# Earlier modulation-unit schedule and PE clock-keeping matmuls before the tail of the first projection group

A Trainium2 kernel in raw Bass, reviewed for correctness before it was run.

## The reference

~~~python
import jax, jax.numpy as jnp
from jax import lax
import numpy as np
D_MODEL = 2048
BATCH = 1
SEQ = 256
DEPTH = 2
CTX_LEN = 256
GRID_W = 64
HEAD_DIM = 128
N_HEADS = (D_MODEL // 2) // HEAD_DIM
N_KV_HEADS = N_HEADS // 4
GQA_GROUP = N_HEADS // N_KV_HEADS
Q_WIDTH = N_HEADS * HEAD_DIM
KV_WIDTH = N_KV_HEADS * HEAD_DIM
N_FOURIER_GROUPS = 4
FOURIER_WIDTH = D_MODEL // 2
FOURIER_GROUP_DIM = FOURIER_WIDTH // N_FOURIER_GROUPS
EVEN_IN_WIDTH = FOURIER_WIDTH + Q_WIDTH + 2 * KV_WIDTH
EVEN_MIX_WIDTH = FOURIER_WIDTH + Q_WIDTH
WINDOW = 128
BLOCK = 128
ATTN_SCALE = HEAD_DIM ** -0.5
ROPE_THETA = 10000.0
ROPE_AXIS_DIM = HEAD_DIM // 2
CONV_WIDTH = 3
CONV_DIM = D_MODEL
D_FF = 4 * D_MODEL
N_MOD = 6
NORM_EPS = 1e-6
NEG_INF = -1e30
kernel_name = "hybrid_fourier_swa_shortconv_dit"
def rmsnorm(t, gain):
    tf = t.astype(jnp.float32)
    tf = tf * lax.rsqrt(jnp.mean(tf * tf, axis=-1, keepdims=True) + NORM_EPS)
    return tf.astype(t.dtype) * gain
def modulate(t, gain, shift, scale):
    return rmsnorm(t, gain) * (1 + scale) + shift
def axial_rope_tables(n_tok):
    rows = n_tok // GRID_W
    row = jnp.repeat(jnp.arange(rows, dtype=jnp.float32), GRID_W)
    col = jnp.tile(jnp.arange(GRID_W, dtype=jnp.float32), rows)
    inv_freq = ROPE_THETA ** (-jnp.arange(0, ROPE_AXIS_DIM, 2, dtype=jnp.float32) / ROPE_AXIS_DIM)
    ang = jnp.stack([row[:, None] * inv_freq, col[:, None] * inv_freq], axis=1)
    return jnp.cos(ang), jnp.sin(ang)
def apply_axial_rope(t, cos, sin):
    b, n, h, _ = t.shape
    tf = t.astype(jnp.float32).reshape(b, n, h, 2, 2, ROPE_AXIS_DIM // 2)
    t1, t2 = tf[..., 0, :], tf[..., 1, :]
    cs, sn = cos[None, :, None], sin[None, :, None]
    out = jnp.stack([t1 * cs - t2 * sn, t2 * cs + t1 * sn], axis=-2)
    return out.reshape(b, n, h, HEAD_DIM).astype(t.dtype)
def to_heads(t, n_heads):
    return t.reshape(t.shape[0], t.shape[1], n_heads, HEAD_DIM)
def fourier_mix(u):
    b, n, _ = u.shape
    ug = u.astype(jnp.float32).reshape(b, n, N_FOURIER_GROUPS, FOURIER_GROUP_DIM)
    y = jnp.fft.fft2(ug, axes=(1, 3)).real * (n * FOURIER_GROUP_DIM) ** -0.5
    return y.reshape(b, n, FOURIER_WIDTH).astype(u.dtype)
def sink_logits(sink):
    return sink.astype(jnp.float32).reshape(N_KV_HEADS, GQA_GROUP, 1, 1)
def sink_softmax(scores, sink_l):
    m = sink_l
    for s in scores:
        m = jnp.maximum(m, s.max(axis=-1, keepdims=True))
    exps = [jnp.exp(s - m) for s in scores]
    den = jnp.exp(sink_l - m)
    for e in exps:
        den = den + e.sum(axis=-1, keepdims=True)
    return [e / den for e in exps]
def band_blocks(t):
    b, n = t.shape[:2]
    tb = t.reshape(b, n // BLOCK, BLOCK, N_KV_HEADS, HEAD_DIM)
    tp = jnp.pad(tb, ((0, 0), (1, 1), (0, 0), (0, 0), (0, 0)))
    return jnp.concatenate([tp[:, :-2], tp[:, 1:-1], tp[:, 2:]], axis=2)
def window_attention(q, k, v, k_ctx, v_ctx, sink):
    b, n = q.shape[:2]
    nb = n // BLOCK
    qb = q.reshape(b, nb, BLOCK, N_KV_HEADS, GQA_GROUP, HEAD_DIM)
    kb, vb = band_blocks(k), band_blocks(v)
    s_loc = jnp.einsum('bnqkgd,bnskd->bnkgqs', qb, kb, preferred_element_type=jnp.float32) * ATTN_SCALE
    s_ctx = jnp.einsum('bnqkgd,bckd->bnkgqc', qb, k_ctx, preferred_element_type=jnp.float32) * ATTN_SCALE
    qi = jnp.arange(BLOCK)[:, None]
    kj = jnp.arange(3 * BLOCK)[None, :]
    kpos = (jnp.arange(nb)[:, None, None] - 1) * BLOCK + kj
    valid = (jnp.abs(kj - BLOCK - qi) <= WINDOW) & (kpos >= 0) & (kpos < n)
    s_loc = jnp.where(valid[None, :, None, None], s_loc, NEG_INF)
    p_loc, p_ctx = sink_softmax([s_loc, s_ctx], sink_logits(sink))
    o = (jnp.einsum('bnkgqs,bnskd->bnqkgd', p_loc.astype(v.dtype), vb)
         + jnp.einsum('bnkgqc,bckd->bnqkgd', p_ctx.astype(v.dtype), v_ctx))
    return o.reshape(b, n, Q_WIDTH)
def context_attention(q_c, k_c, v_c, sink):
    b, m = q_c.shape[:2]
    qg = q_c.reshape(b, m, N_KV_HEADS, GQA_GROUP, HEAD_DIM)
    s = jnp.einsum('bqkgd,bckd->bkgqc', qg, k_c, preferred_element_type=jnp.float32) * ATTN_SCALE
    (p,) = sink_softmax([s], sink_logits(sink))
    o = jnp.einsum('bkgqc,bckd->bqkgd', p.astype(v_c.dtype), v_c)
    return o.reshape(b, m, Q_WIDTH)
def split_even(p):
    return jnp.split(p, [FOURIER_WIDTH, FOURIER_WIDTH + Q_WIDTH, FOURIER_WIDTH + Q_WIDTH + KV_WIDTH], axis=-1)
def short_conv_mix(u, w_in, conv_w, w_out):
    gb, gc, xv = jnp.split(u @ w_in, 3, axis=-1)
    z = gc * xv
    zp = jnp.pad(z, ((0, 0), (1, 1), (0, 0)))
    y = conv_w[0] * zp[:, :-2] + conv_w[1] * zp[:, 1:-1] + conv_w[2] * zp[:, 2:]
    return (gb * y) @ w_out
def sq_relu_mlp(u, w1, w2):
    return jnp.square(jax.nn.relu(u @ w1)) @ w2
def setup_inputs(seed: int = 0) -> dict:
    key = jax.random.key(seed)
    ks = jax.random.split(key, 16)
    n_att = (DEPTH + 1) // 2
    n_conv = DEPTH // 2
    def nrm(k, shape, fan_in):
        return jax.random.normal(k, shape, jnp.float32) * fan_in ** -0.5
    return {
        "x": jax.random.normal(ks[0], (BATCH, SEQ, D_MODEL), jnp.float32),
        "c": jax.random.normal(ks[1], (BATCH, D_MODEL), jnp.float32),
        "ctx": jax.random.normal(ks[2], (BATCH, CTX_LEN, D_MODEL), jnp.float32),
        "c_ctx": jax.random.normal(ks[3], (D_MODEL,), jnp.float32),
        "w_mod": nrm(ks[4], (DEPTH, D_MODEL, N_MOD * D_MODEL), D_MODEL),
        "b_mod": 0.01 * jax.random.normal(ks[5], (DEPTH, N_MOD * D_MODEL), jnp.float32),
        "norm_gains": 1.0 + 0.01 * jax.random.normal(ks[6], (DEPTH, 4, D_MODEL), jnp.float32),
        "att_w_in": nrm(ks[7], (n_att, D_MODEL, EVEN_IN_WIDTH), D_MODEL),
        "att_sink": jax.random.normal(ks[8], (n_att, N_HEADS), jnp.float32),
        "att_w_out": nrm(ks[9], (n_att, EVEN_MIX_WIDTH, D_MODEL), EVEN_MIX_WIDTH),
        "conv_w_in": nrm(ks[10], (n_conv, D_MODEL, 3 * CONV_DIM), D_MODEL),
        "conv_w": nrm(ks[11], (n_conv, CONV_WIDTH, CONV_DIM), CONV_WIDTH),
        "conv_w_out": nrm(ks[12], (n_conv, CONV_DIM, D_MODEL), CONV_DIM),
        "mlp_w1": nrm(ks[13], (DEPTH, D_MODEL, D_FF), D_MODEL),
        "mlp_w2": nrm(ks[14], (DEPTH, D_FF, D_MODEL), D_FF),
    }
def reference(x, c, ctx, c_ctx, w_mod, b_mod, norm_gains, att_w_in, att_sink, att_w_out,
              conv_w_in, conv_w, conv_w_out, mlp_w1, mlp_w2):
    n_tok = x.shape[1]
    cos, sin = axial_rope_tables(n_tok)
    silu_c = jax.nn.silu(c)
    silu_cc = jax.nn.silu(c_ctx)
    h_ctx = ctx
    for l in range(DEPTH):
        g = norm_gains[l]
        is_attn = l % 2 == 0
        ctx_update = any(j % 2 == 0 for j in range(l + 1, DEPTH))
        sh_m, sc_m, gt_m, sh_f, sc_f, gt_f = [t[:, None] for t in
                                              jnp.split(silu_c @ w_mod[l] + b_mod[l], N_MOD, axis=-1)]
        if is_attn or ctx_update:
            csh_m, csc_m, cgt_m, csh_f, csc_f, cgt_f = jnp.split(silu_cc @ w_mod[l] + b_mod[l], N_MOD, axis=-1)
        ux = modulate(x, g[0], sh_m, sc_m)
        if is_attn:
            a = l // 2
            w_in, w_out, sink = att_w_in[a], att_w_out[a], att_sink[a]
            uc = modulate(h_ctx, g[0], csh_m, csc_m)
            if ctx_update:
                f_c, q_c, k_c, v_c = split_even(uc @ w_in)
            else:
                k_c, v_c = jnp.split(uc @ w_in[:, FOURIER_WIDTH + Q_WIDTH:], 2, axis=-1)
            k_c, v_c = to_heads(k_c, N_KV_HEADS), to_heads(v_c, N_KV_HEADS)
            f_x, q_x, k_x, v_x = split_even(ux @ w_in)
            q_x = apply_axial_rope(to_heads(q_x, N_HEADS), cos, sin)
            k_x = apply_axial_rope(to_heads(k_x, N_KV_HEADS), cos, sin)
            v_x = to_heads(v_x, N_KV_HEADS)
            attn_x = window_attention(q_x, k_x, v_x, k_c, v_c, sink)
            mix_x = jnp.concatenate([fourier_mix(f_x), attn_x], axis=-1) @ w_out
            if ctx_update:
                attn_c = context_attention(to_heads(q_c, N_HEADS), k_c, v_c, sink)
                mix_c = jnp.concatenate([fourier_mix(f_c), attn_c], axis=-1) @ w_out
        else:
            m = l // 2
            mix_x = short_conv_mix(ux, conv_w_in[m], conv_w[m], conv_w_out[m])
            if ctx_update:
                mix_c = short_conv_mix(modulate(h_ctx, g[0], csh_m, csc_m), conv_w_in[m], conv_w[m], conv_w_out[m])
        x = x + gt_m * rmsnorm(mix_x, g[1])
        x = x + gt_f * rmsnorm(sq_relu_mlp(modulate(x, g[2], sh_f, sc_f), mlp_w1[l], mlp_w2[l]), g[3])
        if ctx_update:
            h_ctx = h_ctx + cgt_m * rmsnorm(mix_c, g[1])
            h_ctx = h_ctx + cgt_f * rmsnorm(sq_relu_mlp(modulate(h_ctx, g[2], csh_f, csc_f), mlp_w1[l], mlp_w2[l]), g[3])
    return x
_drawn_inputs = setup_inputs
def setup_inputs(seed=0):
    import zlib
    import numpy as np
    out = dict(_drawn_inputs(seed))
    spreads = {}
    factors = {'b_mod': 2.704, 'norm_gains': 3.884, 'att_sink': 8.0}
    for name, (base, spread) in spreads.items():
        noise = np.random.default_rng([zlib.crc32(name.encode()), seed]).standard_normal(out[name].shape)
        drawn = base * np.exp(spread * noise) if base else spread * noise
        out[name] = __import__('jax').numpy.asarray(drawn.astype(out[name].dtype))
    for name, factor in factors.items():
        out[name] = (out[name] * factor).astype(out[name].dtype)
    return out
~~~

## The kernel before

This version passed the check below.

Parts that the change does not touch are left out, as marked.

~~~python
from contextlib import ExitStack
import concourse.bass as bass
from concourse import mybir
F32 = mybir.dt.float32
F32R = mybir.dt.float32r
ALU = mybir.AluOpType
ACT = mybir.ActivationFunctionType
AX_X = mybir.AxisListType.X
RADD = bass.bass_isa.ReduceOp.add
P = 128
D = 2048
T = 256
KC = D // P
GW = 512
SLOTS = 4
CPS = 2
SL = KC // CPS
HEADS, KV_HEADS, HD = 8, 2, 128
GQA = HEADS // KV_HEADS
FG = 4
D_FF = 4 * D
SCALE = float(HD) ** -0.5
EPS_COL, SEL_COL, TAB_FIRST, TAB_W = 256, 258, 260, 2052
HALF = D // 2
UNIT = KC
START_SLABS = 4 * KC
START_F = 3 * KC
EARLY = 8
START_SLOTS = SLOTS + EARLY
PG_Q, PG_KV, PG_F, PG_WO = 0, 2, 3, 5
ATT_COLS = (1024, 1536, 2048, 0, 512)
PG_MLP = (9, 57)
PG_CONV, PG_CO = 41, 53
W_KV, W_F = 2 * SL, 3 * SL
def slab_of(pg):
    return SL * pg
UNITS = [(0, 4, 0), (0, 4, 1), (0, 3, 0), (0, 2, 0), (0, 2, 1), (0, 3, 1), (0, 5, 0),
         (1, 0, 0), (1, 0, 1), (1, 1, 0), (1, 1, 1), (1, 2, 0), (0, 5, 1), (1, 2, 1),
         (1, 3, 0), (1, 3, 1), (1, 4, 0), (1, 4, 1), (1, 5, 0), (1, 5, 1)]
MIX_UNITS = (2, 3)
LATE_UNIT, LATE_SLOTS = 4, 3
ACT_PAIRS = (1, 3, 5)
DVE_FIRST = 2
POOL_FIRST = 5
COLUMN_UNITS = (5, 17)
GATES = (3, 4, 6, 11, 12, 13, 18, 19)
U_WO, U_MLP0, U_CO, U_MLP1 = 5, 6, 17, 18
PAIRS = KC // 2
UNIT_AT = ((0,), (1,), (), (), (), (2,), (3,), ())
UNIT_EARLY = ((0, ((0,), (1,), (), (2,), (), (3,), (4,), ())), (5, ((0,), (1,), (), (2,), (), (3,), (4,), ())),
              (10, ((0,), (1,), (2,), (), (3,), (4,), (5,), ())), (16, ()))
def sums_before(pg):
    return 2 * pg - 1
def by_tokens(pg):
    return PG_F <= pg < PG_WO + 4 or PG_CO <= pg < PG_CO + 4 or any(
        pg0 <= pg < pg0 + 32 and (pg - pg0) % 8 >= 4 for pg0 in PG_MLP)
def copies_before(pg):
    return 2 * sum(1 for g in range(pg) if g != PG_KV and not by_tokens(g))
def halves_before(pg):
    return pg - (pg > PG_KV)
def pooled_before(un):
    if isinstance(un, int):
        return un - POOL_FIRST - sum(1 for c in COLUMN_UNITS if c < un)
    return un - (POOL_FIRST + 1)
def masks_before(un):
    return pooled_before(un) - sum(1 for g in GATES if POOL_FIRST <= g < un)
def first_slab(un):
    return (un - 3) * UNIT
def unit_col(u):
    l, v, h = UNITS[u]
    return l * 6 * KC + v * KC + h * (KC // 2)
def backbone_program(nc, x_in, c_in, ctx_in, c_ctx, w_mod, b_mod, gains, att_w_in, sink, att_w_out,
                     conv_w_in, conv_w, conv_w_out, mlp_w1, mlp_w2, tables, out):
    with ExitStack() as ctx:
        def sb(name, shape, dt=F32):
            return ctx.enter_context(nc.sbuf_tensor(name, shape, dt))
        def sem(name):
            return ctx.enter_context(nc.semaphore(name))
        x = sb("x", [P, 2, D])
        u = sb("u", [P, KC, 2 * T], F32R)
        with nc.sbuf_tensor("early", [P, EARLY, 1024], F32) as early:
            pass
        h = sb("h", [P, KC, 2 * T], F32R)
        y = sb("y", [P, KC, T])
        fq = sb("fq", [P, KC, T])
        raw = sb("raw", [P, SLOTS, 1024])
        whi = sb("whi", [P, SLOTS, 1024], F32R)
        wlo = sb("wlo", [P, SLOTS, 1024], F32R)
        mraw = sb("mraw", [P, 2, HALF])
        acc = sb("acc", [P, 2, HALF])
        red = sb("red", [P, HALF])
        kv = sb("kv", [P, D])
        tab = sb("tab", [P, TAB_W])
        tmp = [sb(f"tmp{i}", [P, 2, T]) for i in range(2)]
        diag = sb("diag", [P, 4, P])
        st = sb("st", [P, 64])
        junk = sb("junk", [P, GW])
        small = sb("small", [P, 400])
        vt = sb("vt", [P, 12 * KC])
        modc = sb("modc", [P, 2, 2 * KC])
        cs = sb("cs", [P, 2 * KC])
        sg = sb("sg", [P, 2 * KC])
        der = sb("der", [P, KC])
        t8 = sb("t8", [P, KC // 2])
        nsink = sb("nsink", [P, 2, HEADS])
        sinkr = sb("sinkr", [1, HEADS])
        sm = sb("sm", [P, 5, 2 * HEADS])
        ps = ctx.enter_context(nc.psum_tensor("ps", [P, 8, 512], F32))
        ident, ones = tab[:, 0:128], tab[:, 128:256]
        cosT, sinT = tab[:, 260:516], tab[:, 516:772]
        masks = (tab[:, 772:900], tab[:, 900:1028])
        dft = tab[:, 1028:2052].rearrange("p (k n) -> p k n", k=2)
        eps, sel = tab[:, EPS_COL:EPS_COL + 1], tab[:, SEL_COL:SEL_COL + 2]
        crs = junk[:, :].rearrange("p (k m) -> p k m", k=KC)
        cT, gT = small[:, 0:32], small[:, 32:160]
        bT, cwT = small[:, 160:352], small[:, 352:400]
        kT = kv[:, 0:1024].rearrange("p (k t) -> p k t", k=KV_HEADS)
        v = kv[:, 1024:2048].rearrange("p (k d) -> p k d", k=4)
        yf = y[:, :, :].rearrange("p c t -> p (c t)")
        ff = fq[:, :, :].rearrange("p c t -> p (c t)")
        qs = [y[:, 4 * i:4 * i + 2, :] for i in range(2)]
        qsw = [y[:, 4 * i + 2:4 * i + 4, :] for i in range(2)]
        fin = yf[:, 2048:4096].rearrange("p (a n) -> p a n", a=2)
        qh = fq[:, 0:8, :]
        prob = [yf[:, 512 * i:512 * i + 512] for i in range(2)]
        probT = [ff[:, 2048 + 1024 * i:3072 + 1024 * i].rearrange("p (k q) -> p k q", k=4) for i in range(2)]
        row = (red[:, :], acc[:, 1, :])
        mix_row = (red[:, :], ff[:, 0:HALF])
        late_sum = early[:, LATE_SLOTS, :]
        first_row = diag[:, 2, :]
        yt = yf.rearrange("p (a d) -> p a d", a=2)
        ucs = (tuple(yf[:, 1024 + GW * m:1024 + GW * (m + 1)] for m in range(2)),
               tuple(tmp[m][:, :, :].rearrange("p c t -> p (c t)") for m in range(2)))
        whole = [tmp[a][:, :, :].rearrange("p c t -> p (c t)") for a in range(2)]
        gate = (kv[:, :], ff[:, 0:D], kv[:, :], ff[:, 0:D])
        bias_row = tab[:, 1028:2052]
        sqj = [ff[:, 2048 + GW * i:2048 + GW * (i + 1)] for i in range(4)]
        mt = [fq[:, 8 + 2 * i:10 + 2 * i, :] for i in range(2)]
# ... lines 139 to 197 left out
        def right(slot, half):
            return ps[:, 4 * slot + 2 * half:4 * slot + 2 * half + 2, T:2 * T]
        def two_tiles(bank):
            return ps[:, bank, :].rearrange("p (c t) -> p c t", c=2)
        def row_of(pg, a):
            return ps[:, 4 * (pg % 2) + a, :]
# ... lines 204 to 209 left out
        def _(sp):
            def rows(t):
                return t.rearrange("(c p) -> c p", p=P)
            stage = acc[:, 0, :]
            sp.dma_start(tab[:, 0:TAB_FIRST], tables[:, 0:TAB_FIRST]).then_inc(tab_landed, 16)
            sp.dma_start(stage[0:16, 0:128], rows(c_in.rearrange("a d -> (a d)"))).then_inc(small_landed, 16)
            sp.dma_start(stage[16:32, 0:128], rows(c_ctx)).then_inc(small_landed, 16)
# ... lines 217 to 244 left out
            def stage_loads(w0, wt, row0, col0, un, n_m, l, mcol, ahead, early=False, gate_un=None):
                for i in range(4):
                    source = ahead if i == 3 else out_slab((i + 1) * GW) if wt is None else group_slabs(
                        wt, row0, col0 + (i + 1) * GW)
                    k0, at = UNIT_EARLY[i] if early else (4 * i, UNIT_AT)
                    load_step(w0 + SL * (i + 1), source, first_slab(un) + k0, k0, l, mcol, at if n_m else ())
                    if gate_un is not None and i == 0:
# ... lines 252 to 293 left out
            for w in range(SLOTS, SL):
                att_slab(w)
            sp.dma_start(tab[:, TAB_FIRST:TAB_W], tables[:, TAB_FIRST:TAB_W]).then_inc(tab_landed, 16)
            first_unit_slab(0)
            first_unit_slab(1)
# ... lines 299 to 324 left out
            gate_rows(3)
            stage_loads(slab_of(PG_WO), None, 0, 0, U_WO, 4, 0, mcol(U_WO), group_slabs(mlp_w1[0], 0, 0), True,
                        gate_un=4)
            def mlp_loads(l, u0, loop_units, ahead):
# ... lines 329 to 332 left out
                                gate_un=gate1)
                    stage_loads(w0 + q * 64 + 32, w2, q * D, 0, un + 1, n_m, ml[1], mc2, nxt, early, gate2)
                if l == 0:
                    quarter(0, u0, 4, (0, 1), 5 * D, 0, group_slabs(w1, 0, D))
                else:
                    quarter(0, u0, 4, (1, 1), 5 * D, 5 * D + HALF, group_slabs(w1, 0, D))
                with sp.Fori(1, 3) as q:
                    quarter(q, q * 2 + u0, loop_units, (1, 1), q * D - HALF, q * D,
                            group_slabs(w1, 0, q * D + D))
                quarter(3, u0 + 6, loop_units, (0, 1), 5 * D + HALF, 2 * D + HALF, ahead, True,
                        (11, 19)[l], (12, None)[l])
            ci, co = conv_w_in[0], conv_w_out[0]
            gate_rows(6)
            mlp_loads(0, U_MLP0, 4, group_slabs(ci, 0, D))
            gate_rows(13)
            for t in range(4):
                for j in range(3):
                    wt, col0 = ((ci, 2 * D + t * GW), (ci, t * GW), (ci, D + (t + 1) * GW) if t < 3 else (co, 0))[j]
                    un, k0 = conv_unit(3 * t + j)
                    load_step(slab_of(PG_CONV + 3 * t + j + 1), group_slabs(wt, 0, col0), first_slab(un) + k0, k0, 1,
                              mcol(un))
            stage_loads(slab_of(PG_CO), co, 0, 0, U_CO, 4, 1, mcol(U_CO), group_slabs(mlp_w1[1], 0, 0), True)
            gate_rows(18)
            mlp_loads(1, U_MLP1, 0, None)
            for a in range(2):
                for b in range(4):
                    sp.wait_ge(x_step, 24 + 4 * a + b + 1)
                    sp.dma_start(out[0, a * P:(a + 1) * P, b * 512:(b + 1) * 512],
                                 x[:, a, b * 512:(b + 1) * 512]).then_inc(out_stored, 16)
            sp.wait_ge(out_stored, 16 * 8)
        @block.tensor
        def _(pe):
            stage = acc[:, 0, :]
            pe.wait_ge(tab_landed, 16)
            pe.wait_ge(small_landed, 7 * 16)
            for n, col, dst in ((32, 0, 0), (128, 128, 32), (96, 256, 160), (96, 384, 256), (48, 512, 352)):
                last = pe.transpose(ps[:, 3, dst:dst + n], stage[0:n, col:col + 128], ident[0:n, 0:n])
            last.then_inc(small_t, 1)
            pe.matmul(ps[:, 2, 0:HEADS], ones[0:1, :], sinkr[:, :], start=True, stop=True).then_inc(sink_b, 1)
            def turn_pair(src, d0, b, bank, turned):
                for c in range(2):
                    for a in range(2):
                        k = 2 * b + c
                        last = pe.matmul(ps[:, bank, c * T + a * P:c * T + (a + 1) * P], src[:, a, k * P:(k + 1) * P],
                                         diag[:, d0 + a, :], start=True, stop=True)
                last.then_inc(turned, 1)
            def turn_rows(hv):
                pe.wait_ge(row_copied, hv + 1)
                if hv == 3:
                    pe.wait_ge(modc_step, 1)
                for c in range(8):
                    last = pe.matmul(ps[:, 5 if hv == 2 else 4, hv * 16 + 2 * c:hv * 16 + 2 * c + 2], row[hv % 2][:, c * P:(c + 1) * P],
                                     sel, start=True, stop=True)
                last.then_inc(row_t, 1)
            def beside_slab(w):
                if 0 <= w - PE_TURN_CTX < 8:
                    i = w - PE_TURN_CTX
                    if i == 0:
                        pe.wait_ge(diag_ready, 1)
                    if i >= 2:
                        pe.wait_ge(ctx_copied, i - 1)
                    turn_pair(yt, 2, i, 6 + i % 2, ctx_t)
                if 0 <= w - PE_TURN_X < 8:
                    i = w - PE_TURN_X
                    if i == 0:
                        pe.wait_ge(diag_ready, 2)
                        pe.wait_ge(ctx_copied, 8)
                    if i >= 2:
                        pe.wait_ge(x_copied, i - 1)
                    turn_pair(x, 0, i, 6 + i % 2, x_t)
                if w % KC == PE_TURN_ROWS and w > KC:
                    turn_rows(w // KC - 1)
            def group_slab(pg, slot, src, s):
                for half in range(2):
                    for c in range(CPS):
                        k = s * CPS + c
                        for m in (2 * half, 2 * half + 1):
                            cols = slice(c * GW + m * P, c * GW + (m + 1) * P)
                            bank = ps[:, 4 * slot + m, :]
                            pe.matmul(bank, whi[:, s % SLOTS, cols], src[:, k, :], start=(k == 0), stop=False)
                            last = pe.matmul(bank[:, 0:T], wlo[:, s % SLOTS, cols], src[:, k, 0:T], start=False,
                                             stop=(k == KC - 1))
                    if s == SL - 1 and half == 0:
                        last.then_inc(half_done, 1)
                last.then_inc(slab_used, 1)
            def first_group_slab(s):
                pe.wait_ge(lo_ready, s + 1)
                pe.wait_ge(u_ready, s + 1)
                group_slab(PG_Q, 0, u, s)
            pe.wait_ge(crs_ready, 1)
            for w in range(START_SLABS):
                hv, k = divmod(w, KC)
                beside_slab(w)
                if k == 0 and hv == 1:
                    pe.wait_ge(small_copied, 1)
                    pe.wait_ge(sink_copied, 1)
                if k == 0 and hv == 2:
                    pe.wait_ge(row_copied, 1)
                if k == 0 and hv == 3:
                    pe.wait_ge(x_copied, 8)
                pe.wait_ge(start_landed[start_slot(w)], 16 * start_rounds(w))
                for n in range(2):
                    tile = 32 * ((k + 2 * n) % 4)
                    last = pe.matmul(ps[tile:tile + 32, (0, 2, 0, 6)[hv] + n, :], crs[:, k, :],
                                     start_slab(w)[:, n * 512:(n + 1) * 512], start=(k < 4), stop=(k >= KC - 4),
                                     tile_position=(0, tile))
                last.then_inc(start_used, 1)
                if w in PE_FIRST:
                    first_group_slab(PE_FIRST.index(w))
            turn_rows(3)
            for s in range(SLOTS, SL):
                first_group_slab(s)
            def group(pg, slot, src, slab_waits=None, ahead=None):
                w0 = slab_of(pg)
                for s in range(SL):
                    if ahead is not None:
                        ahead(s)
                    pe.wait_ge(lo_ready, w0 + (s + 1))
                    if slab_waits is not None:
                        slab_waits(s)
                    group_slab(pg, slot, src, s)
            def token_group(pg, slot, src, slab_waits, closing=False, order=tuple(range(SL)), src2=None):
                w0 = slab_of(pg)
                def products(s, a):
                    for c in range(CPS):
                        k = order[s] * CPS + c
                        left_src = src2 if src2 is not None and k >= KC // 2 else src
                        high = left_src[:, k, a * P:(a + 1) * P]
                        low = left_src[:, k, T + a * P:T + (a + 1) * P]
                        cols = slice(c * GW, (c + 1) * GW)
                        o = ps[:, 4 * slot + a, :]
                        first, final = s == 0 and c == 0, s == SL - 1 and c == CPS - 1
                        pe.matmul(o, high, whi[:, s % SLOTS, cols], start=first, stop=False)
                        pe.matmul(o, high, wlo[:, s % SLOTS, cols], start=False, stop=False)
                        last = pe.matmul(o, low, whi[:, s % SLOTS, cols], start=False, stop=final)
                    return last
                def slab_waits_all(s):
                    pe.wait_ge(lo_ready, w0 + (s + 1))
                    if slab_waits is not None:
                        slab_waits(s)
                for s in range(SL - SLOTS if closing else SL):
                    slab_waits_all(s)
                    for a in range(2):
                        last = products(s, a)
                        if s == SL - 1 and a == 0:
                            last.then_inc(half_done, 1)
                    last.then_inc(slab_used, 1)
                if closing:
                    for s in range(SL - SLOTS, SL):
                        slab_waits_all(s)
                        last = products(s, 0)
                    last.then_inc(half_done, 1)
                    for s in range(SL - SLOTS, SL):
                        products(s, 1).then_inc(slab_used, 1)
            def group_kv():
                for s in range(SL):
                    pe.wait_ge(lo_ready, W_KV + s + 1)
                    pe.wait_ge(c_ready, s // 2 + 1)
                    for c in range(CPS):
                        k = s * CPS + c
                        for i, src in enumerate((u, h)):
                            for m in range(2):
                                cols = slice(c * GW + m * P, c * GW + (m + 1) * P)
                                o = ps[:, i, m * T:(m + 1) * T]
                                pe.matmul(o, whi[:, s % SLOTS, cols], src[:, k, 0:T], start=(k == 0 and m == 0),
                                          stop=False)
                                pe.matmul(o, whi[:, s % SLOTS, cols], src[:, k, T:2 * T], start=False, stop=False)
                                pe.matmul(o, wlo[:, s % SLOTS, cols], src[:, k, 0:T], start=False,
                                          stop=(k == KC - 1 and m == 1))
                            for a in range(2):
                                cols = slice(c * GW + 2 * P, (c + 1) * GW)
                                o = ps[:, 2 + i, a * T:(a + 1) * T]
                                high = src[:, k, a * P:(a + 1) * P]
                                low = src[:, k, T + a * P:T + (a + 1) * P]
                                pe.matmul(o, high, whi[:, s % SLOTS, cols], start=(k == 0 and a == 0), stop=False)
                                pe.matmul(o, high, wlo[:, s % SLOTS, cols], start=False, stop=False)
                                last = pe.matmul(o, low, whi[:, s % SLOTS, cols], start=False,
                                                 stop=(k == KC - 1 and a == 1))
                    last.then_inc(slab_used, 1)
            def as_u_comes(base):
                return lambda s: pe.wait_ge(u_ready, base + s + 1)
            group(PG_Q + 1, 1, u)
            pe.wait_ge(sum_done, 2)
            pe.wait_ge(modc_step, 4)
            group_kv()
            pe.wait_ge(sum_done, 4)
            pe.wait_ge(tab_landed, 32)
            def fourier_slab(i):
                w = W_F + i
                pe.wait_ge(lo_ready, w + 1)
                if i == SL:
                    pe.wait_ge(sum_done, sums_before(PG_F) + 2)
                for a in range(2):
                    o = ps[:, 4 + a, :]
                    for c in range(CPS):
                        k = i % SL * CPS + c
# ... lines 529 to 548 left out
            def scores(un):
# ... lines 550 to 555 left out
                pe.matmul(ps[:, un % 2, :], qh[:, hd, qt * P:(qt + 1) * P], kT[:, hd // GQA, :],
                          start=True, stop=True).then_inc(s_done, 1)
            def turn_probs(un):
                pe.wait_ge(pn_ready, un + 1)
# ... lines 560 to 563 left out
                for kt in range(4):
                    last = pe.transpose(ps[:, 2, kt * P:(kt + 1) * P], prob[un % 2][:, kt * P:(kt + 1) * P],
                                        ident)
                last.then_inc(pt_done, 1)
            def values(hd):
# ... lines 569 to 575 left out
                last.then_inc(pv_done, 1)
            def token_dft(g):
                pe.wait_ge(sum_done, sums_before(PG_F) + 2 * (g // 2 + 1))
                if g == 0:
                    pe.wait_ge(sum_done, sums_before(PG_F) + 4)
                else:
                    pe.wait_ge(fa_copied, 4 * g)
                for m in range(2):
                    for a in range(2):
                        last = pe.matmul(ps[:, 4 + m, :], fin[:, a, g * T + m * P:g * T + (m + 1) * P], dft[:, a, :],
                                         start=(a == 0), stop=(a == 1))
                    last.then_inc(fa_done, 1)
            def channel_dft(g):
                pe.wait_ge(fa_copied, 4 * g + 4)
                if g < 2:
                    pe.wait_ge(p_ready, 2 * HEADS - 1 + g)
                else:
                    pe.wait_ge(f_ready, g - 1)
                for m in range(2):
                    for i in range(4):
                        trig, kc = divmod(i, 2)
                        last = pe.matmul(ps[:, g % 2, m * T:(m + 1) * T],
                                         dft[:, kc, trig * T + m * P:trig * T + (m + 1) * P],
                                         ucs[g % 2][kc][:, trig * T:(trig + 1) * T], start=(i == 0), stop=(i == 3))
                last.then_inc(fb_done, 1)
            def unit_columns(un):
                src, pick = ((acc[:, 0, :], ones[:, 0:2]), (acc[:, 1, :], ones[:, 0:2]), (mix_row[0], sel))[un]
                for c in range(KC // 2):
                    last = pe.matmul(ps[:, 6, 16 * un + 2 * c:16 * un + 2 * c + 2], src[:, c * P:(c + 1) * P],
                                     pick, start=True, stop=True)
                if un == 2:
                    last.then_inc(columns_done, 1)
            for t in range(24):
                if t < 2 * SL:
                    fourier_slab(t)
                else:
                    stage_dft, g = DFT_ORDER[t - 2 * SL]
                    (channel_dft if stage_dft else token_dft)(g)
                if 0 <= t - 4 < 2 * HEADS:
                    turn_probs(t - 4)
                if 0 <= t - 2 < 2 * HEADS:
                    scores(t - 2)
                if t >= 7 and t % 2 and t // 2 - 3 < HEADS:
                    values(t // 2 - 3)
                for n in mix_slabs(t):
                    mix_slab(n)
                if t == 21:
                    pe.wait_ge(mix_copied, 2)
                    pe.wait_ge(m_used, UNIT)
                if t == 22:
                    pe.wait_ge(m_used, DVE_FIRST * UNIT)
                if t >= 21:
                    unit_columns(t - 21)
            def spread_gate(i, bank):
                pick, rows = ((first_row, mix_row[1]), (ones, late_sum))[i]
                for n in range(2):
                    last = pe.matmul(ps[:, bank + n, :], pick, rows[:, n * 512:(n + 1) * 512], start=True, stop=True)
                last.then_inc(gate_spread, 1)
            def sum_columns(un):
                pe.wait_ge(m_used, first_slab(un) + UNIT)
                pe.wait_ge(mod_ready, un)
                for c in range(KC // 2):
                    last = pe.matmul(ps[:, 6, 2 * c:2 * c + 2], acc[:, un % 2, c * P:(c + 1) * P], ones[:, 0:2],
                                     start=True, stop=True)
                last.then_inc(columns_done, 1)
            def out_waits(s):
                if s == 0:
                    pe.wait_ge(o_ready, HEADS)
                if s == 1:
                    pe.wait_ge(pt_copied, 2 * HEADS)
                    pe.wait_ge(first_row_ready, 1)
                    pe.wait_ge(mix_copied, 2)
                    spread_gate(0, 2)
                if s >= SL // 2:
                    pe.wait_ge(f_ready, s - SL // 2 + 1)
                if s == SL // 2 + 1:
                    pe.wait_ge(mod_ready, 3)
                    pe.wait_ge(late_used, UNIT)
                    spread_gate(1, 6)
            for i in range(4):
                if i >= 2:
                    pe.wait_ge(sum_done, sums_before(PG_WO + i - 1))
                token_group(PG_WO + i, (PG_WO + i) % 2, u,
                            (out_waits, None, None, lambda s: sum_columns(U_WO) if s == 4 else None)[i], closing=(i == 3),
                            order=OUT_ORDER, src2=h)
            def keep_clock(bank, n):
                for _ in range(n):
                    pe.matmul(ps[:, bank, :], ident, tab[:, 0:512], start=True, stop=True)
            def turns(j, slot):
                def turn_half(b, a):
                    for c in range(2):
                        k = 2 * b + c
                        last = pe.transpose(ps[:, turn_bank(slot, b), c * T + a * P:c * T + (a + 1) * P],
                                            yt[:, a, k * P:(k + 1) * P], ident)
                    if a:
                        last.then_inc(u_t, 1)
                def turn(b):
                    if b % 2 == 0:
                        pe.wait_ge(x_scaled, 6 * j + b)
                    if b in (5, 7):
                        pe.wait_ge(act_shifted, 3 * j + (b - 3) // 2)
                    elif b >= 4:
                        pe.wait_ge(u_shifted, shifts_through(j, b - 4))
                    turn_half(b, 0)
                    turn_half(b, 1)
                def ahead(s):
                    if s == 0:
                        pe.wait_ge(first_scaled, 3 * j + 1)
                        turn_half(0, 0)
                        turn_half(1, 0)
                        keep_clock(4 * (1 - slot) + 3, 4)
                        for b in range(2):
                            pe.wait_ge(first_scaled, 3 * j + 2 + b)
                            turn_half(b, 1)
                        keep_clock(4 * (1 - slot) + 3, 2)
                    elif s == 1:
                        turn(2)
                        turn(3)
                    elif s < SL - 2:
                        turn(s + 2)
                return ahead
            def mlp_groups(l):
                pg0, n0 = PG_MLP[l], 32 * l
                def quarter(q, opened=False):
                    for i in range(4):
                        if not (opened and i == 0):
                            pe.wait_ge(sum_done, q * 16 + sums_before(pg0 + i - 1))
                        start = opened and i == 0
                        group(q * 8 + (pg0 + i), (pg0 + i) % 2, u, as_u_comes((8, 24)[l]) if start else None,
                              turns(2 * l, (pg0 + 1) % 2) if start else None)
                    for i in range(4):
                        pe.wait_ge(sum_done, q * 16 + sums_before(pg0 + 4 + i - 1))
                        token_group(q * 8 + (pg0 + 4 + i), (pg0 + i) % 2, h, lambda s: pe.wait_ge(h_ready, q * 8 + (n0 + s + 1)),
                                    closing=(i == 3 and isinstance(q, int) and q == 3))
                quarter(0, opened=True)
                with pe.Fori(1, 3) as q:
                    quarter(q)
                quarter(3)
            mlp_groups(0)
            for i in range(12):
                if i:
                    pe.wait_ge(sum_done, sums_before(PG_CONV + i - 1))
                group(PG_CONV + i, (PG_CONV + i) % 2, u, None if i else as_u_comes(16),
                      None if i else turns(1, (PG_CONV + 1) % 2))
            for i in range(4):
                pe.wait_ge(sum_done, sums_before(PG_CO + i - 1))
                def slab_waits(s):
                    pe.wait_ge(conv_ready, s + 1)
                    if i == 3 and s == 4:
                        sum_columns(U_CO)
                token_group(PG_CO + i, (PG_CO + i) % 2, h, slab_waits, closing=(i == 3))
            mlp_groups(1)
        @block.scalar
        def _(act):
            def hi(w, s):
                act.wait_ge(w_landed[s], w * 4 + (16 - 4 * s))
                if not (isinstance(w, int) and w < SLOTS):
                    act.wait_ge(slab_used, w - (SLOTS - 1))
                act.activation(whi[:, s, :], raw[:, s, :], ACT.Copy).then_inc(hi_ready, 1)
            def step(w, evict=None, after=None, closing=False):
                for s in range(2 if closing else SL):
                    if s == 3 and evict:
                        evict()
                    hi(w + s, s % SLOTS)
                    if s == 3 and after:
                        after()
                if closing:
                    if evict:
                        evict()
                    if after:
                        after()
            act.wait_ge(small_copied, 1)
            act.activation(sg[:, :], cT, ACT.Exp, scale=-1.0).then_inc(silu_exp, 1)
# ... lines 749 to 755 left out
            def copy_row(hv):
# ... lines 757 to 759 left out
                if hv >= 2:
                    act.wait_ge(row_t, hv - 1)
                bank = (0, 2, 0, 6)[hv]
                act.activation(row[hv % 2].rearrange("p (m n) -> p m n", m=2), ps[:, bank:bank + 2, :],
                               ACT.Copy).then_inc(row_copied, 1)
            act.wait_ge(ctx_landed, 16)
# ... lines 766 to 1032 left out
        def _(dve):
# ... lines 1034 to 1082 left out
            def stage_units(un, n_m, i, parity, early=False):
                k0, at = UNIT_EARLY[i] if early else (4 * i, UNIT_AT)
                def f(s):
                    if n_m and s < len(at):
# ... lines 1087 to 1090 left out
            def finish_unit(un, col, masks=None):
                dve.wait_ge(unit_summed, pooled_before(un) + 1)
                dve.wait_ge(mod_ready, un)
                blocks = red[:, :].rearrange("p (c f) -> p c f", f=P)
                dve.tensor_tensor(blocks, blocks, ident.unsqueeze(1).broadcast_to([P, KC // 2, P]),
                                  ALU.mult).then_inc(unit_masked, 1)
                dve.wait_ge(unit_masked, (masks_before(un) if masks is None else masks) + 1)
# ... lines 1098 to 1148 left out
            def diagonals(d0, r):
                dve.tensor_scalar(diag[:, d0, :], ident, r[:, 0:1], None, ALU.mult)
                dve.tensor_scalar(diag[:, d0 + 1, :], ident, r[:, 1:2], None, ALU.mult).then_inc(diag_ready, 1)
            def both(a):
                return a.unsqueeze(2).broadcast_to([P, KC, 2])
# ... lines 1154 to 1390 left out
            def out_units(un):
                return lambda i: stage_units(un, 4, i, un % 2, True)
            last_stage(0, PG_WO, out_units(U_WO), slab_of(PG_MLP[0]), False, ((3,), (4,), (), (5,)))
            def boundary(j, scale, gain, shift, w0):
# ... lines 1395 to 1428 left out
            def mlp(l, u0, loop_units):
# ... lines 1430 to 1477 left out
                w1_steps(0, u0, 4)
                w2_steps(0, u0 + 1, 4, True)
                finish(u0)
                with dve.Fori(1, 3) as q:
# ... lines 1482 to 1490 left out
                def closing_units(i):
                    return stage_units(u0 + 7, loop_units, i, 1, True)
                last_stage(1 + 2 * l, pg0 + 28, closing_units, slab_of(PG_CONV) if l == 0 else None, True,
                           ((), (u0 + 6,)) if loop_units else ())
            boundary(0, 4 * KC, 2 * KC, 3 * KC, slab_of(PG_MLP[0]))
# ... lines 1496 to 1584 left out
OUT_ORDER = tuple((s + SL // 2) % SL for s in range(SL))
DFT_ORDER = ((0, 0), (0, 1), (1, 0), (0, 2), (1, 1), (0, 3), (1, 2), (1, 3))
MIX_COPIES = (10, 18)
LATE_AT = {18: (0, 1), 19: (2, 3), 20: (4, 5), 21: (6, 7, 8), 22: (9, 10, 11), 23: (12, 13, 14), 24: (15,)}
FIRST_SLABS = (((), (), (), (), (0,), (), (), (1,)), ((2,), (3,), (4,), (5,), (6,), (), (), (7,)))
FIRST_LOADS = {16: (2,), 19: (3,), 20: (4,), 21: (5,), 22: (6,), 23: (7,), 24: (8,), 27: (9,), 28: (10,), 29: (11,),
# ... lines 1591 to 1593 left out
LOAD_CTX, LOAD_X = 3, 5
PE_TURN_CTX, PE_TURN_X, PE_TURN_ROWS = 8, 20, 1
PE_FIRST = (54, 56, 58, 60)
def conv_unit(i):
    return 14 + i // 4, 4 * (i % 4)
MOD_NEEDED = (6, 11, 18)
# ... lines 1600 to 1624 left out
_INS = ["x", "c", "ctx", "c_ctx", "w_mod", "b_mod", "norm_gains", "att_w_in", "att_sink", "att_w_out", "conv_w_in",
        "conv_w", "conv_w_out", "mlp_w1", "mlp_w2"]
def kernel(**inputs):
# ... lines 1628 to 1634 left out
    args = [nc.dram_tensor(n, a.shape, _mybir.dt.from_np(a.dtype), kind="ExternalInput").ap()
            for n, a in arrays.items()]
    args.append(nc.dram_tensor("out_0_dram", (1, T, D), F32, kind="ExternalOutput").ap())
# ... lines 1638 to 1641 left out
~~~

## The change

The change moves the sixteen slabs of each "early" modulation unit into the first two of a stage's four groups, one slab per weight slab, so the unit's sum is ready well before it is needed. It also moves `keep_clock` up in the tensor program and calls it once after `turn_rows(3)`. Four dummy matmuls into bank 7 keep the PE busy while it waits for the remaining slabs of the first query group. Their results are never read, because the next group starts bank 7 afresh.

~~~diff
--- before.py
+++ after.py
@@ -46,10 +46,9 @@
 GATES = (3, 4, 6, 11, 12, 13, 18, 19)
 U_WO, U_MLP0, U_CO, U_MLP1 = 5, 6, 17, 18
 PAIRS = KC // 2
 UNIT_AT = ((0,), (1,), (), (), (), (2,), (3,), ())
-UNIT_EARLY = ((0, ((0,), (1,), (), (2,), (), (3,), (4,), ())), (5, ((0,), (1,), (), (2,), (), (3,), (4,), ())),
-              (10, ((0,), (1,), (2,), (), (3,), (4,), (5,), ())), (16, ()))
+UNIT_EARLY = ((0, tuple((s,) for s in range(SL))), (8, tuple((s,) for s in range(SL))), (16, ()), (16, ()))
 def sums_before(pg):
     return 2 * pg - 1
 def by_tokens(pg):
     return PG_F <= pg < PG_WO + 4 or PG_CO <= pg < PG_CO + 4 or any(
@@ -414,8 +413,11 @@
                                              stop=(k == KC - 1))
                     if s == SL - 1 and half == 0:
                         last.then_inc(half_done, 1)
                 last.then_inc(slab_used, 1)
+            def keep_clock(bank, n):
+                for _ in range(n):
+                    pe.matmul(ps[:, bank, :], ident, tab[:, 0:512], start=True, stop=True)
             def first_group_slab(s):
                 pe.wait_ge(lo_ready, s + 1)
                 pe.wait_ge(u_ready, s + 1)
                 group_slab(PG_Q, 0, u, s)
@@ -439,8 +441,9 @@
                 last.then_inc(start_used, 1)
                 if w in PE_FIRST:
                     first_group_slab(PE_FIRST.index(w))
             turn_rows(3)
+            keep_clock(7, 4)
             for s in range(SLOTS, SL):
                 first_group_slab(s)
             def group(pg, slot, src, slab_waits=None, ahead=None):
                 w0 = slab_of(pg)
@@ -657,11 +660,8 @@
                     pe.wait_ge(sum_done, sums_before(PG_WO + i - 1))
                 token_group(PG_WO + i, (PG_WO + i) % 2, u,
                             (out_waits, None, None, lambda s: sum_columns(U_WO) if s == 4 else None)[i], closing=(i == 3),
                             order=OUT_ORDER, src2=h)
-            def keep_clock(bank, n):
-                for _ in range(n):
-                    pe.matmul(ps[:, bank, :], ident, tab[:, 0:512], start=True, stop=True)
             def turns(j, slot):
                 def turn_half(b, a):
                     for c in range(2):
                         k = 2 * b + c
~~~

## The check

The check is the build for the chip, then a run in the instruction-level simulator with its race detector on. The run must end, and the outputs must be finite and agree with the reference within bounds. The ways it can end:

A. it passes
B. a data race: two accesses to the same memory (SBUF, PSUM or DRAM) that nothing orders, a PSUM bank conflict among them
C. a semaphore race: a wait that different increments can meet, or an increment or clear that is not ordered with a wait and can change what the wait sees
D. deadlock or hang: instructions wait on each other for ever, whether the build finds the cycle, the simulator stops, or the run times out
E. NaN or inf turns up in an output or on the way
F. wrong values: finite, but they differ from the reference by more than the check allows
G. a read of memory that was never written or still holds another tile's data, or an access out of bounds
H. the build refuses the kernel: no space, an operand or instruction that the hardware rules do not allow, or a check of the builder such as low-precision accumulation
I. the chip stops the program with an error

## The review, before the run

**Operands of the new `keep_clock(7, 4)`.** Each dummy matmul is `pe.matmul(ps[:, bank, :], ident, tab[:, 0:512], ...)`, so it reads `tab` columns 0 to 511. The table arrives in two DMAs:
- `sp.dma_start(tab[:, 0:TAB_FIRST], ...)` with `TAB_FIRST = 260`.
- `sp.dma_start(tab[:, TAB_FIRST:TAB_W], ...)`, issued only after `for w in range(SLOTS, SL): att_slab(w)`.

Before the new call, PE has waited only for `pe.wait_ge(tab_landed, 16)`. Its `pe.wait_ge(tab_landed, 32)` comes after `group_kv()`, two projection groups later. Columns 260 to 511, 252 per partition, are therefore read with no wait on their writer.

No other shown wait closes the gap. `turn_rows(3)` waits for `row_copied` 4 and `modc_step` 1. The first is ACT's copy of banks 6 and 7. The second is a modulation-column step, with no visible reason to wait for the rope half of the table. `first_group_slab(0..3)` waits for `lo_ready` and `u_ready` of slabs 0 to 3, whose loads precede the second table DMA. The Trainium skill's DMA page says data has landed only when the completion semaphore has its full count, so issue order gives nothing.

**Likely timing.** SP probably issues the second table DMA once raw slots are free for slabs 4 to 7, around PE's `PE_FIRST` slab at w = 60. It queues behind four weight slabs of 128 × 1024 × 4 bytes = 512 KiB each. PE reaches the new call just after w = 63 and one row copy, so the DMA is probably still in flight. An earlier landing would still be unordered. In the simulator an unwritten column still holds NaN fill.

The older calls inside `turns` run after the wait for 32. Moving the definition up is harmless, but the new call site does not inherit that wait.

**PSUM bank 7.** Its last users are the `hv == 3` start products in banks 6 and 7, read by ACT's `copy_row(3)`. `turn_rows(3)` waits for `row_copied` 4, so that read is finished. The x-turn copies are covered by `pe.wait_ge(x_copied, 8)`. Query group 0 uses banks 0 to 3. Query group 1 uses banks 4 to 7 and opens bank 7 with `start=(k == 0)` across 512 columns, so any garbage is overwritten. The bank is safe, and a NaN there should not reach the output.

**`UNIT_EARLY` counts.** Before: 5 + 5 + 6 + 0 = 16 slabs from k0 = 0, 5, 10, 16. After: 8 + 8 + 0 + 0 = 16 from k0 = 0, 8, 16, 16. Indices within a stage are relative to k0, so every k from 0 to 15 occurs once. SP's `stage_loads` and DVE's `stage_units` read the same constant. DVE guards an empty tuple with `s < len(at)`; SP already received `()` for the old fourth stage.

**Unit buffers.** `mraw` has two slots. Load order and `m_used` order remain k order, and the old table already had consecutive slabs at steps 0, 1, 2. Accumulation still starts at step 0, so first use of `acc[:, un % 2, :]` does not move. `sum_columns(U_WO)` still waits for `first_slab(un) + UNIT`. Finishing unit 5 remains in stage 3. The hidden load and gate lines leave slight hang risk.

**Semaphores, shapes, numerics.** The dummy matmuls increment nothing. Shapes are 128 × 128 against 128 × 512, all F32, in one bank. Modulation accumulation order is unchanged.

**Least trusted place:** the read of `tab[:, 260:512]` in the new call against the second table DMA. The race detector should report it. The same defect could surface first as a read of unwritten memory or an intermediate NaN.

Chances: A 6%, B 64%, C 2%, D 4%, E 9%, F 1%, G 12%, H 1%, I 1%.

Forecast: B.

## The result

The version failed with a data race.

~~~text
RaceCondition: Single-core race (core 0)
READ(tab) without proper synchronization with prior op WRITE(tab) that updates tab_landed to 32, but this READ only waited on tab_landed >= 16. The prior op is SDMA packets on HWDGE queue of SP (qSPDynamicHW) engines 0,1,2,3,4,5,6,7,8,9,10,11,12,13,14,15 (#82 on engine 0).
Prior Instruction I-194 :  SP DMACopy out=[dt.float32@tab_set+260:[[2052, 128], [1, 1792]]] in=[dt.float32@tables_dram_set+260:[[2052, 128], [1, 1792]]] queue=qSPDynamicHW mode=Copy oob_is_err=True cce_op=AluOpType.bypass single_packet=False ant_dge_precooked=True  update:S[tab_landed]+=16
Current Instruction I-3382 :  PE Matmult out=[dt.float32@ps_set+3584:[[4096, 128], [1, 512]]] in=[dt.float32@tab_set:[[2052, 128], [1, 512]], dt.float32@tab_set:[[2052, 128], [1, 128]]] start_tensor_calc=True stop_tensor_calc=True tile_size=(128, 128) tile_position=(0, 0) 
~~~

## The repair

A later version passed the same check. Against the failing version:

~~~diff
--- before.py
+++ after.py
@@ -408,21 +408,21 @@
                         for m in (2 * half, 2 * half + 1):
                             cols = slice(c * GW + m * P, c * GW + (m + 1) * P)
                             bank = ps[:, 4 * slot + m, :]
                             pe.matmul(bank, whi[:, s % SLOTS, cols], src[:, k, :], start=(k == 0), stop=False)
                             last = pe.matmul(bank[:, 0:T], wlo[:, s % SLOTS, cols], src[:, k, 0:T], start=False,
                                              stop=(k == KC - 1))
                     if s == SL - 1 and half == 0:
                         last.then_inc(half_done, 1)
                 last.then_inc(slab_used, 1)
-            def keep_clock(bank, n):
+            def keep_clock(bank, n, wide=512):
                 for _ in range(n):
-                    pe.matmul(ps[:, bank, :], ident, tab[:, 0:512], start=True, stop=True)
+                    pe.matmul(ps[:, bank, 0:wide], ident, tab[:, 0:wide], start=True, stop=True)
             def first_group_slab(s):
                 pe.wait_ge(lo_ready, s + 1)
                 pe.wait_ge(u_ready, s + 1)
                 group_slab(PG_Q, 0, u, s)
             pe.wait_ge(crs_ready, 1)
             for w in range(START_SLABS):
                 hv, k = divmod(w, KC)
                 beside_slab(w)
                 if k == 0 and hv == 1:
@@ -436,19 +436,19 @@
                 for n in range(2):
                     tile = 32 * ((k + 2 * n) % 4)
                     last = pe.matmul(ps[tile:tile + 32, (0, 2, 0, 6)[hv] + n, :], crs[:, k, :],
                                      start_slab(w)[:, n * 512:(n + 1) * 512], start=(k < 4), stop=(k >= KC - 4),
                                      tile_position=(0, tile))
                 last.then_inc(start_used, 1)
                 if w in PE_FIRST:
                     first_group_slab(PE_FIRST.index(w))
             turn_rows(3)
-            keep_clock(7, 4)
+            keep_clock(7, 8, T)
             for s in range(SLOTS, SL):
                 first_group_slab(s)
             def group(pg, slot, src, slab_waits=None, ahead=None):
                 w0 = slab_of(pg)
                 for s in range(SL):
                     if ahead is not None:
                         ahead(s)
                     pe.wait_ge(lo_ready, w0 + (s + 1))
                     if slab_waits is not None:
~~~

## Which parts matter

Each of these was run through the same check:

- only the part of the repair at lines 417 to 419 (from `def keep_clock(bank, n):`) of the failing version: failed with a data race, as before

## Why

**The fault.** The new call site of `keep_clock` reads table columns that PE has not waited for. Each matmul is `pe.matmul(ps[:, bank, :], ident, tab[:, 0:512], start=True, stop=True)`, so its moving operand covers columns 0 to 511 of `tab`.

The table is filled by two DMAs on SP, each adding 16 to `tab_landed`:
- `tab[:, 0:TAB_FIRST]` with `TAB_FIRST = 260`, which holds `ident`, `ones`, `eps` and `sel`.
- `tab[:, TAB_FIRST:TAB_W]`, columns 260 to 2051, issued after the `att_slab` loop for slabs 4 to 7.

Before `keep_clock(7, 4)` the only wait on `tab_landed` that PE has executed is `pe.wait_ge(tab_landed, 16)`. Its wait for 32 stands further on in the tensor program, after `group(PG_Q + 1, 1, u)` and `group_kv()`. The operand and the second DMA overlap in columns 260 to 511, which is 252 columns per partition.

**How the message follows.** The prior instruction writes `tab_set+260` with `[1, 1792]`, and 2052 − 260 = 1792, so it is the second table DMA. The current one is a PE matmul that reads `tab_set` with `[1, 512]` and writes `ps_set+3584`, which is bank 7 (7 × 512). The other operand, `ident`, is 128 columns wide and lies wholly in the first DMA.

The bank alone does not name the call. The calls in `turns` go to bank `4 * (1 - slot) + 3`, which is also 7 for slot 0, and their slots `(pg + 1) % 2` are 0 for starting groups 9, 41 and 57. Those calls come after the wait for 32 in PE order, though, while the message says this read waited only on 16. Only the new call fits.

Moving the definition of `keep_clock` is harmless. The older calls are covered by a wait that precedes them; the new call stands before it.

**The repair.** `keep_clock` gains a `wide` parameter that bounds both the PSUM output and the table operand. The call becomes `keep_clock(7, 8, T)` with `T = 256`. The read is now `tab[:, 0:256]`, inside the 260 columns of the first DMA, which the wait for 16 covers. The conflicting read is gone, so this is a cure and does not merely quiet the check.

The partial run decides which line acts. With only the new definition the kernel failed as before, because the default `wide=512` left the call reading the same columns. The third argument at the call is what removes the overlap, and the definition is needed so that the call can take it. The call line alone was not run; the old two-parameter definition has no place for a third argument.

The count of 8 does not bear on the race. It keeps the number of streamed columns: 8 × 256 = 4 × 512 = 2048.

`UNIT_EARLY` is untouched by the repair and the later version passed, so the new unit schedule is not at fault.

A wait for `tab_landed` 32 in front of the old call would also order the read, but could stall PE at the place meant to keep it busy (not run).

**Not settled.** The runs do not show whether the second DMA had landed when the matmul read. The detector objects to the missing order, whatever bytes were read. They also do not show whether an unwritten read or a NaN would have been reported next.

## On a chip

The read would race on a chip too: the DMA page of the Trainium skill says that data has landed only once the full completion count has arrived. By the printed code the harm stays in bank 7, whose dummy result no shown line reads and which `group(PG_Q + 1, 1, u)` restarts with `start=(k == 0)` over all 512 columns, so the output should be unaffected; no chip run is shown.

## The review in hindsight

The review named the cause and the right letter. The deciding step was to list the columns that the moved helper reads, 0 to 511, against the two table DMAs split at `TAB_FIRST = 260`. It then found that PE "has waited only for `pe.wait_ge(tab_landed, 16)`" with the wait for 32 two groups later. It also checked whether `turn_rows(3)` or the `lo_ready` and `u_ready` waits could order the write by another route.

It rightly kept the helper's relocation apart from the new call: "the new call site does not inherit that wait".

Its timing paragraph, "the DMA is probably still in flight", is not confirmed by the message. The verdict did not rest on it, since the review added that an earlier landing "would still be unordered". Its clearing of the `UNIT_EARLY` change agrees with the repair, which leaves that constant alone and passes.

## What to carry to other kernels

When a helper is called from an earlier place, list every byte range it reads and check that the waits before the new place cover the writer of each range; waits that protected the old call sites do not move with it. Where one buffer is filled by several DMAs that count on one semaphore, compare the slice bounds with the split and the waited value with the count of the last DMA the slice touches. Check as well whether DMAs on that semaphore can be in flight together: their increments then mix, and a value below the total does not tell which of them has landed. A dummy instruction whose result is thrown away still makes real reads, and the race detector holds it to the same order. Narrowing the operand to the part already waited for removed the race here.
